# A change to a kernel

A Trainium2 kernel in raw Bass. Each change is traced through the code before it is run; then its result is given, and at the end why.

## The inputs

From the reference program:

~~~python
D_MODEL = 1024
BATCH = 1
SEQ = 256
DEPTH = 1
N_META = 16
SSD_EXPAND = 2
D_INNER = SSD_EXPAND * D_MODEL
SSD_HEADDIM = 64
SSD_HEADS = D_INNER // SSD_HEADDIM
SSD_GROUPS = 4
SSD_HPG = SSD_HEADS // SSD_GROUPS
D_STATE = 128
CONV_K = 4
CONV_DIM = D_INNER + 2 * SSD_GROUPS * D_STATE
CHUNK = 256
DT_MIN = 1e-3
DT_MAX = 1e-1
MLA_HEADS = 16
QK_NOPE = 64
QK_ROPE = 32
V_HEAD = 64
Q_LORA = 384
KV_LORA = 256
ROPE_THETA = 10000.0
Q_BLOCK = 128
N_EXPERTS = 32
TOP_K = 4
D_EXPERT = D_MODEL
SWIGLU_ALPHA = 1.702
SWIGLU_LIMIT = 7.0
MOE_BLOCK = 256
EPS = 1e-5
MLA_EPS = 1e-6
IN_SPLITS = [
    D_INNER,
    D_INNER + CONV_DIM,
    D_INNER + CONV_DIM + SSD_HEADS,
    D_INNER + CONV_DIM + SSD_HEADS + Q_LORA,
    D_INNER + CONV_DIM + SSD_HEADS + Q_LORA + KV_LORA + QK_ROPE,
]
IN_COLS = IN_SPLITS[-1] + 2 * D_MODEL
kernel_name = "meta_ssd_mla_gated_moe_block"
~~~

The reference program's inputs, by name, type and shape:

~~~text
x: float32 [1, 256, 1024]
meta_tokens: float32 [16, 1024]
norm_mix: float32 [1, 1024]
w_in: float32 [1, 1024, 7872]
conv_w: float32 [1, 4, 3072]
conv_b: float32 [1, 3072]
dt_bias: float32 [1, 32]
a_log: float32 [1, 32]
d_skip: float32 [1, 32]
ssd_norm: float32 [1, 2048]
w_ssd_out: float32 [1, 2048, 1024]
q_norm: float32 [1, 384]
w_uq: float32 [1, 384, 1536]
kv_norm: float32 [1, 256]
w_ukv: float32 [1, 256, 2048]
w_o: float32 [1, 1024, 1024]
w_out: float32 [1, 1024, 1024]
norm_ffn: float32 [1, 1024]
w_router: float32 [1, 1024, 32]
b_router: float32 [1, 32]
w_mlp1: float32 [1, 32, 1024, 2048]
b_mlp1: float32 [1, 32, 2048]
w_mlp2: float32 [1, 32, 1024, 1024]
b_mlp2: float32 [1, 32, 1024]
norm_final: float32 [1024]
~~~

## The kernel

This version passes the check below. Parts that the changes do not touch are left out, as marked.

~~~python
import concourse.bass as bass
from concourse import mybir
from contextlib import ExitStack
# ... lines 4 to 10 stand in the diff
P = 128
D = 1024
KD = D // P
NMETA, SEQ = 16, 256
NB = 3
L = NMETA + SEQ
# ... lines 17 to 24 left out
NOPE, ROPE, VH = 64, 32, 64
QH = NOPE + ROPE
QL, KVL = 384, 256
KQ, KKV = QL // P, KVL // P
E = 32
TOPK = 4
DE = 1024
SLOTS = 64
EPS, MLA_EPS = 1e-5, 1e-6
ALPHA, LIMIT = 1.702, 7.0
NEG = -1.0e30
# ... lines 36 to 47 left out
SLOT_OF = {"dkv": 0, "qa": 1, "B": 2, "C": 0, "uq0": 1, "uq1": 2, "ukv": 0, "xs0": 1, "xs1": 2, "xs2": 1, "xs3": 2, "z0": 1}
# ... lines 49 to 52 left out
NSLOT, SLOT = 6, 4096
# ... lines 54 to 67 left out
def meta_ssd_mla_moe(nc, x, meta, slabs, vecs, rows, w1, b1, w2, b2, out):
    ctx = ExitStack()
    with ctx:
        def sb(name, cols, dt=F32):
            return ctx.enter_context(nc.sbuf_tensor(name, [P, cols], dt))
        IN_WORK = NSLOT * SLOT
        overlays, end = {}, 0
        with ExitStack() as lent:
            for name, at, n in [("hn_lo", 3 * SLOT, KD * L), ("AT_hi", 3 * SLOT + 3072, SEQ),
# ... lines 77 to 80 left out
                if at > end:
                    lent.enter_context(nc.sbuf_tensor(f"before_{name}", [P, at - end], F32))
                overlays[name] = lent.enter_context(nc.sbuf_tensor(name, [P, n], F32R))
                end = at + n
        ring = sb("ring", NSLOT * SLOT)
        work = sb("work", WORK)
        vec = sb("vec", VEC_COLS)
        shifted = sb("shifted", 2 * P)
        ident = shifted[:, P - NMETA:2 * P - NMETA]
        ones = sb("ones", P)
# ... lines 91 to 100 stand in the diff
            return work[:, at:at + n]
        def sm(at, n):
            return small[:, at:at + n]
        def v(name, i=0, n=None):
            a, b = VEC[name]
            return vec[:, a + i:(b if n is None else a + i + n)]
# ... lines 107 to 116 left out
        R = 13824
# ... lines 118 to 120 left out
        PAIR = 2 * QH
# ... lines 122 to 148 left out
        ysq = w(R + 4096, 1024).rearrange("p (i t) -> p i t", i=4)
# ... lines 150 to 152 left out
        rstd_g, tmp_g = w(R + 6656, GROUPS * 256), w(R + 7680, GROUPS * 256)
        gt = w(3072, 4096).rearrange("p (c t) -> p c t", c=16)
        mT = w(7168, 2048).rearrange("p (k t) -> p k t", k=KD)
        mtmp = w(11264, 512).rearrange("p (i t) -> p i t", i=2)
        xres = w(9216, 2048).rearrange("p (b d) -> p b d", b=2)
        h1 = xres
# ... lines 159 to 165 stand in the diff
        b2all = w(2048, 512)
        xg = w(3072, 512)
        xgT = w(3584, 512).rearrange("p (j t) -> p j t", j=4)
# ... lines 169 to 177 left out
        hot = w(24832, 128).rearrange("p (b s) -> p b s", b=2)
        bsel = w(24960, SLOTS)
        pw = w(25024, 2)
# ... lines 181 to 185 left out
        rsx, rsk, rsq = sm(8, 3), sm(11, 3), sm(14, 2)
        dtv, dta, dt = sm(16, 96), sm(112, 96), sm(208, 96)
        dA, As = sm(304, 96), sm(400, 96)
        AT = sm(496, 256)
        negA = sm(752, 32)
        rmax, nmax = sm(784, 2), sm(786, 4).rearrange("p (i b) -> p i b", i=2)
        rsum = sm(790, 4).rearrange("p (i b) -> p i b", i=2)
        rinv = sm(794, 2)
        kr = w(R + 6912, 192).rearrange("p (i b r) -> p i b r", i=4, b=NB)
# ... lines 195 to 202 stand in the diff
        ssh4 = sm(560, 4).rearrange("p (b n) -> p b n", b=2)
        PW = sm(624, 132).rearrange("p (i e) -> p i e", i=4)
        ssh, rsh, cmax = sm(796, 2), sm(798, 2), sm(800, 1)
        nrt = sm(801, 3)
        rsxq = sm(804, 2)
        def sem(name):
            return ctx.enter_context(nc.semaphore(name))
# ... lines 210 to 213 left out
        xres_in, rows_in, bias_in = sem("xres_in"), sem("rows_in"), sem("bias_in")
# ... lines 215 to 236 left out
        xtr_done, xdt_ready = sem("xtr_done"), sem("xdt_ready")
        ssdy_done, ssdy_read, y2_ready, ysq_ready = sem("ssdy_done"), sem("ssdy_read"), sem("y2_ready"), sem("ysq_ready")
        ysum_ready, gsum_done, gsum_read, yn_ready = sem("ysum_ready"), sem("gsum_done"), sem("gsum_read"), sem("yn_ready")
# ... lines 240 to 246 stand in the diff
        moe_zero, moe_step = sem("moe_zero"), sem("moe_step")
        hot_ready, hotw_ready, bsel_ready = sem("hot_ready"), sem("hotw_ready"), sem("bsel_ready")
        gather_done, xg_ready, xg_trans, xgT_ready = sem("gather_done"), sem("xg_ready"), sem("xg_trans"), sem("xgT_ready")
# ... lines 250 to 260 left out
        def slab(name):
            at = SLOT_OF[name] * SLOT
# ... lines 263 to 292 left out
        def _(sp):
# ... lines 294 to 306 left out
            def load_w1(e, k, odd):
                buf, arrival = (w1_odd, w1_odd_in) if odd else (w1_sb, w1_in)
                sp.dma_start(buf[k], w1[bass.ds(e * D + k * P, P), :]).then_inc(arrival[k], 16)
# ... lines 310 to 344 left out
            sp.wait_ge(xn_ready, 4)
            load_w1(1, 6, True)
            sp.wait_ge(h1_squared, 4)
# ... lines 348 to 360 left out
            sp.wait_ge(count_ready, 1)
# ... lines 362 to 378 left out
        def _(pool):
            steps = 0
            def link(ins):
                nonlocal steps
                steps += 1
                ins.then_inc(pool_step, 1)
                pool.wait_ge(pool_step, steps)
            link(pool.memset(shifted[:, :], 0.0))
            pool.affine_select(out=shifted[:, :], in_=shifted[:, :], pattern=[[-1, 2 * P]], compare_op=ALU.not_equal, fill=1.0,
                               base=P - NMETA, channel_multiplier=1).then_inc(consts_ready, 1)
# ... lines 389 to 393 left out
            pool.tensor_tensor(ident2[:, :], ident[:, 0:E + 1], ident[:, E:2 * E + 1], ALU.add)
            link(pool.memset(ones[:, :], 1.0))
            link(pool.memset(tri[:, :], 1.0))
            link(pool.affine_select(out=tri[:, 0:P], in_=tri[:, 0:P], pattern=[[1, P]], compare_op=ALU.is_ge, fill=0.0,
                                    base=0, channel_multiplier=-1))
# ... lines 399 to 407 stand in the diff
                link(pool.tensor_scalar(ztanh[:, c % 2, :], ztanh[:, c % 2, :], 1.0, None, ALU.add))
                if c:
                    pool.wait_ge(y2_ready, c)
# ... lines 411 to 413 left out
            pool.memset(PW[:, :, :], -1.0).then_inc(moe_zero, 1)
# ... lines 415 to 418 left out
            for i in range(2):
                pool.dma_start(b1all[i * E:(i + 1) * E, :].rearrange("e (j c) -> e j c", j=2),
                               b1.rearrange("e (j i c) -> e j i c", j=2, i=2)[:, :, i, :]).then_inc(bias_in, 16)
            for n in range(2):
                pool.dma_start(b2all[SLOTS + n * E:SLOTS + (n + 1) * E, :], b2[:, n * 512:(n + 1) * 512]).then_inc(bias_in, 16)
# ... lines 424 to 427 left out
            pool.dma_start(nf, rows[:, 0:D]).then_inc(rows_in, 16)
            for n in range(2):
                pool.dma_start(nfin[n], rows[:, D + n * 512:D + (n + 1) * 512]).then_inc(rows_in, 16)
            pool.wait_ge(merged, 2 * KD)
            pool.memset(wpad[:, :, :], 0.0).then_inc(moe_zero, 1)
            pool.wait_ge(rows_in, 48)
            for b in range(2):
                for n in range(2):
# ... lines 436 to 444 stand in the diff
            for b in ORDER:
                n = BLOCKS[b][1]
                a.wait_ge(x_in[b], 16 if b else 32)
                a.activation(junk[0:n, b, :], xtok[0:n, b, :], ACT.Square, accum_out=ssx[0:n, b:b + 1]).then_inc(x_squared, 1)
# ... lines 449 to 452 left out
            def hn_hi_of(i):
                a.wait_ge(hnN_ready, i + 1)
                a.activation(hn_hi[:, 4 * i:4 * i + 4, :], hnN[:, 4 * i:4 * i + 4, :], ACT.Copy).then_inc(hn_hi_ready, 1)
            def hi_of(p):
# ... lines 457 to 459 left out
                a.activation(split[p % NSPLIT][:, 0], piece(p), ACT.Copy).then_inc(hi_ready, 1)
            for i, b in enumerate(ORDER):
                ps = unit("dkv", b)
                n = BLOCKS[b][1]
                a.wait_ge(rsx_ready, i + 1)
                a.activation(junk2[0:n, b * KVL:(b + 1) * KVL], ps[0:n, HEADS_S:HEADS_S + KVL], ACT.Square,
                             scale=rsx[0:n, b:b + 1], accum_out=ssk[0:n, b:b + 1])
                a.activation(mid[0:n, b, :], ps[0:n, 0:DKV], ACT.Copy, scale=rsx[0:n, b:b + 1]).then_inc(proj_read, 1)
# ... lines 468 to 473 left out
            for b in range(2):
                ps = unit("qa", b + 1)
                a.activation(junk2[:, 768 + b * QL:768 + (b + 1) * QL], ps[:, 0:QL], ACT.Square,
                             scale=rsxq[:, b:b + 1], accum_out=ssq[:, b:b + 1])
                a.activation(qa[:, b, :], ps[:, 0:QL], ACT.Copy, scale=rsxq[:, b:b + 1]).then_inc(proj_read, 1)
            def conv_in(c):
                ps = unit("cv", c)
# ... lines 481 to 489 left out
                a.activation(conv[:, c % 3, :], ps[:, 0:L], ACT.Identity, scale=v("conv_w", 4 * c + 3, 1),
                             bias=v("conv_b", c, 1)).then_inc(proj_read, 1)
# ... lines 492 to 503 left out
            a.activation(dt[:, :], dta[:, :], ACT.Exp, scale=-1.0).then_inc(act_step, 1)
            a.activation(negA[:, :], v("a_log"), ACT.Exp).then_inc(act_step, 1)
            a.wait_ge(act_step, 2)
            a.activation(dta[:, :], dt[:, :], ACT.Ln, bias=1.0).then_inc(dt_ln, 1)
            a.wait_ge(latent_trans, 1)
            a.activation(kTh[NOPE:P, 0, :], bank[7][NOPE:P, 0:L], ACT.Copy).then_inc(kpeT_ready, 1)
            a.activation(kTh[0:NOPE, 1, :], bank[7][0:NOPE, 0:L], ACT.Copy).then_inc(kpeT_ready, 1)
# ... lines 511 to 517 left out
            for i in range(8):
                ps = unit("q", i)
                b, part = i % 2, i // 2
                a.activation(q_sb[:, b, part * QL:(part + 1) * QL], ps[:, 0:QL], ACT.Copy,
                             scale=float(QH) ** -0.5).then_inc(proj_read, 1)
            a.wait_ge(cum_read, 1)
            a.activation(AT_hi[:, :], AT[:, :], ACT.Copy).then_inc(AT_hi_ready, 1)
            a.wait_ge(dA_ready, 1)
            for i in range(6):
                ps = unit("v", i)
# ... lines 528 to 535 left out
            def exp_head(h):
                a.wait_ge(scores_read, h + 1)
                a.activation(probs[:, h % 2, 0, 0:L - P], probs[:, h % 2, 0, 0:L - P], ACT.Exp,
                             bias=nmax[:, h % 2, 0:1], accum_out=rsum[:, h % 2, 0:1])
                a.activation(probs[:, h % 2, 1, :], probs[:, h % 2, 1, :], ACT.Exp,
                             bias=nmax[:, h % 2, 1:2], accum_out=rsum[:, h % 2, 1:2]).then_inc(exp_done, 1)
            k_pair(0)
            exp_head(0)
            for h in range(MH):
# ... lines 545 to 550 left out
                if h and h % 2 == 0:
                    a.wait_ge(pv_done, h // 2)
                    a.activation(attn_hi[:, h // 2 - 1, :], bank[3][:, 0:SEQ], ACT.Copy).then_inc(attn_hi_ready, 1)
# ... lines 554 to 556 left out
                a.activation(pT[:, h % 2, 0:3 * P], bank[4][:, 0:3 * P], ACT.Copy).then_inc(pTa_ready, 1)
            tanh_of(8 + MH - 1)
            a.wait_ge(pv_done, KD)
            a.activation(attn_hi[:, KD - 1, :], bank[3][:, 0:SEQ], ACT.Copy).then_inc(attn_hi_ready, 1)
            def diff2_of(c):
# ... lines 562 to 564 left out
                for b, (lo, at) in enumerate(DECAY_AT):
                    col = b * HEADS_S + 2 * c + 1
                    last = a.activation(decay[:, c % 2, 1, at:at + SEQ - lo], bank[4][:, lo:SEQ], ACT.Relu,
                                        scale=-1.0, bias=As[:, col:col + 1])
                last.then_inc(diff2_ready, 1)
            def exp_decay(c):
# ... lines 571 to 573 left out
                a.activation(decay[:, c % 2, 1, :], decay[:, c % 2, 1, :], ACT.Exp, scale=-1.0).then_inc(decay_exp, 1)
            def squares_of(c):
# ... lines 576 to 578 left out
                a.activation(ysq[:, c % 4, :], y2T[:, c, :], ACT.Square, scale=0.5).then_inc(ysq_ready, 1)
# ... lines 580 to 582 left out
            def z_of(c):
                ps = unit("z", c)
# ... lines 585 to 587 left out
                a.activation(zcopy[:, c % 2, :], ps[:, 0:SEQ], ACT.Copy).then_inc(proj_read, 1)
# ... lines 589 to 599 left out
            for u in range(PSO - PG):
# ... lines 601 to 603 left out
                if stage == 3:
                    a.wait_ge(yn_ready, CHUNKS_PER_GROUP * (g + 1))
                    for c in range(CHUNKS_PER_GROUP * g, CHUNKS_PER_GROUP * (g + 1)):
                        a.activation(y2_hi[c], y2T[:, c, :], ACT.Copy).then_inc(y2_hi_ready, 1)
                if u < 16:
                    ps = unit("g", u)
                    a.activation(gt[:, u, :], ps[:, 0:SEQ], ACT.Tanh, scale=0.5).then_inc(proj_read, 1)
            for p in range(PSO + 2, len(PIECES)):
                hi_of(p)
            def square_half(b, n):
                a.wait_ge(h1_ready, 2 * b + n + 1)
                if b:
                    a.wait_ge(h1_squared, 2 * b + n - 1)
                a.activation(hsq[:, n, :], h1[:, b, n * 512:(n + 1) * 512], ACT.Square,
                             accum_out=ssh4[:, b, n:n + 1]).then_inc(h1_squared, 1)
            def xn_copy(b, n):
                a.wait_ge(xn_trans, 2 * b + n + 1)
                a.activation(xnT[:, b, 4 * n:4 * n + 4, :].rearrange("p k t -> p (k t)"), bank[2 * b + n][:, :],
# ... lines 622 to 629 stand in the diff
            square_half(1, 0)
# ... lines 631 to 644 stand in the diff
                def sig_of(t):
                    a.wait_ge(glu_ready, t + 1)
                    a.activation(act[:, :], glu[:, :], ACT.Tanh, scale=0.5 * ALPHA).then_inc(sig_ready, 1)
                def actT_of(t, actT=actT):
                    a.wait_ge(act_trans, t + 1)
                    a.activation(actT[:, :, :].rearrange("p j t -> p (j t)"), bank[7][:, :], ACT.Copy,
                                 scale=0.5).then_inc(actT_ready, 1)
                def ob_of(t, at=6):
                    a.wait_ge(down_done, t + 1)
                    a.activation(ob[:, :], bank[at][:, :], ACT.Copy).then_inc(ob_ready, 1)
                def step(t, gathers, routing):
                    actT_of(t)
                    if routing:
                        a.wait_ge(w_trans, 1)
                        a.activation(wTs[:, :], bank[7][:, 0:SEQ], ACT.Copy).then_inc(wT_ready, 1)
                    if gathers:
                        gathered(t + 3)
                        gatheredT(t + 3)
                    sig_of(t + 1)
# ... lines 664 to 671 stand in the diff
                step(t0, True, r is FIRST)
                with a.Fori(1, E - 2) as e:
# ... lines 674 to 684 stand in the diff
                    expert_round(r)
            for b in range(2):
                a.wait_ge(scattered, b + 1)
                for n in range(2):
                    if b:
                        a.wait_ge(h2_scaled, n + 1)
                    a.activation(hsq_end[:, b, n * 512:(n + 1) * 512], bank[2 * b + n][:, :], ACT.Square,
                                 accum_out=ssh4[:, b, n:n + 1]).then_inc(h2_squared, 1)
            a.wait_ge(rsh_ready, 1)
            for n in range(2):
                half = slice(n * 512, (n + 1) * 512)
                a.activation(fin[:, 1, half], fin[:, 1, half], ACT.Copy, scale=rsh[:, 1:2]).then_inc(y1_ready, 1)
# ... lines 697 to 700 left out
        def _(d):
            steps = 0
            def link(ins):
                nonlocal steps
                steps += 1
                ins.then_inc(dve_step, 1)
                d.wait_ge(dve_step, steps)
# ... lines 708 to 715 left out
            def rsqrt(y, val, tmp, done=None):
# ... lines 717 to 724 left out
                else:
                    last.then_inc(done, 1)
            def rsqrt_col(y, half, done):
                tmp = nrt[0:y.shape[0], 0:1]
                yi = y.bitcast(I32)
                link(d.tensor_scalar(yi, half.bitcast(I32), 1, None, ALU.logical_shift_right))
                link(d.tensor_scalar(yi, yi, -1.0, -554214945.0, ALU.mult, ALU.add))
                for i in range(3):
                    link(d.scalar_tensor_tensor(tmp, y, half, y, ALU.mult, ALU.mult))
                    last = d.scalar_tensor_tensor(y, tmp, -1.5, y, ALU.add, ALU.mult)
                    if i < 2:
                        link(last)
                last.then_inc(done, 1)
# ... lines 738 to 740 left out
            def rstd(dst, src, n, eps, done=None):
                cols = src.shape[1]
# ... lines 743 to 745 left out
            for i in range(6):
# ... lines 747 to 749 left out
                d.tensor_tensor(hnT[:, k:k + 4, t0:t0 + n], bank[i][:, 0:4 * n].rearrange("p (k t) -> p k t", k=4),
                                v("norm_mix", k, 4).unsqueeze(2).to_broadcast([P, 4, n]), ALU.mult).then_inc(hnT_ready, 1)
# ... lines 752 to 755 left out
            d.tensor_tensor(w_router, w_router, v("norm_ffn").unsqueeze(2).to_broadcast([P, KD, E]), ALU.mult).then_inc(wr_ready, 1)
# ... lines 757 to 761 left out
            for i in range(2):
                d.tensor_tensor(hnN[:, 4 * i:4 * i + 4, :], hnT[:, 4 * i:4 * i + 4, :],
                                bank[6][:, 0:L].unsqueeze(1).to_broadcast([P, 4, L]), ALU.mult).then_inc(hnN_ready, 1)
# ... lines 765 to 804 left out
            def silu_of(c):
                d.wait_ge(conv_tanh, c + 1)
                at = slice(NMETA, L) if 4 <= c < 8 else slice(0, L)
# ... lines 808 to 877 left out
            def max_head(h):
# ... lines 879 to 881 left out
                d.tensor_tensor_reduce(out=probs[:, h % 2, 0, 0:L - P], in0=bank[2][:, 0:L - P], in1=keymask[:, P:L],
                                       scale=1.0, scalar=NEG, op0=ALU.add, op1=ALU.max, accum_out=rmax[:, 0:1])
                link(d.tensor_tensor_reduce(out=probs[:, h % 2, 1, :], in0=bank[2][:, L - P:2 * L - P], in1=keymask[:, :],
                                            scale=1.0, scalar=NEG, op0=ALU.add, op1=ALU.max, accum_out=rmax[:, 1:2]))
# ... lines 886 to 924 left out
            def xdt_of(c):
                d.wait_ge(xtr_done, c + 1)
                d.tensor_tensor(xdt[:, c % 2, :, :].rearrange("p b (j t) -> p b j t", j=2),
                                bank[6][:, 0:NB * P].rearrange("p (b j t) -> p b j t", b=NB, j=2),
                                dt.rearrange("p (b h) -> p b h", b=NB)[:, :, 2 * c:2 * c + 2].unsqueeze(3)
                                .to_broadcast([P, NB, 2, VH]), ALU.mult).then_inc(xdt_ready, 1)
# ... lines 931 to 935 left out
            def var_group(g):
                d.wait_ge(gsum_done, CHUNKS_PER_GROUP // 2 * (g + 1))
                d.tensor_scalar(var_g[:, g * SEQ:(g + 1) * SEQ], bank[7][:, 0:SEQ], 1.0 / 512, EPS, ALU.mult,
                                ALU.add).then_inc(gsum_read, 1)
            def ysum_of(c):
                d.wait_ge(ysq_ready, c + 1)
                d.tensor_tensor(ysq[:, c % 4 - 1, :], ysq[:, c % 4 - 1, :], ysq[:, c % 4, :], ALU.add).then_inc(ysum_ready, 1)
# ... lines 943 to 946 left out
            for c in range(NX):
# ... lines 948 to 957 left out
                d.scalar_tensor_tensor(yv, xT[:, c, NMETA:L], v("d_skip", c, 1), bank[3 + 2 * (c % 2)][:, 0:SEQ], ALU.mult,
                                       ALU.add).then_inc(ssdy_read, 1)
# ... lines 960 to 973 left out
            for u in range(PSO - PG):
# ... lines 975 to 979 left out
                if stage is not None:
                    val, rs, tmp = (t[:, g * SEQ:(g + 1) * SEQ] for t in (var_g, rstd_g, tmp_g))
# ... lines 982 to 994 left out
            for m in range(KD):
# ... lines 996 to 999 left out
                link(d.scalar_tensor_tensor(mtmp[:, m % 2, :], gt[:, m, :], 1.0, bank[2 + m % 2][:, 0:SEQ], ALU.add, ALU.mult))
                d.tensor_tensor(mT[:, m, :], mT[:, m, :], mtmp[:, m % 2, :], ALU.add).then_inc(merged, 1)
            d.wait_ge(xres_in, 32)
            def residual_half(b, n):
                d.wait_ge(wout_done, 2 * b + n + 1)
                half = slice(n * 512, (n + 1) * 512)
                d.scalar_tensor_tensor(h1[:, b, half], bank[4 + 2 * n + b][:, :], 0.5, xres[:, b, half], ALU.mult,
# ... lines 1007 to 1035 stand in the diff
            rstd_block(0)
            residual_half(1, 0)
            top4(0)
            d.wait_ge(moe_zero, 1)
            weights(0)
            first_half(1)
            residual_half(1, 1)
            rstd_block(1)
# ... lines 1044 to 1061 stand in the diff
                    def link(ins):
                        nonlocal n
                        n = n + 1
                        ins.then_inc(moe_step, 1)
                        d.wait_ge(moe_step, n)
                    return link
                def again(done, t):
                    if not isinstance(t, int) or t > 0:
                        d.wait_ge(done, t)
                def pick(e, link, gathers):
                    again(hot_ready, t0 + e)
# ... lines 1073 to 1080 stand in the diff
                    d.wait_ge(up_done, t + 1)
                    for i in range(2):
                        hv = bank[4 + i][:, :].rearrange("p (f o) -> p f o", o=2)
# ... lines 1084 to 1096 left out
                    d.scalar_tensor_tensor(act[:, :], act[:, :], 1.0, lin[:, :], ALU.add, ALU.mult).then_inc(act_ready, 1)
# ... lines 1098 to 1111 left out
                def step(t, e, n, more, picks):
                    link = link_at(n)
                    swiglu(t, e, link, more)
                    weighted_hot(t, e, link)
# ... lines 1116 to 1142 stand in the diff
            for b, n in ((1, 0), (1, 1), (0, 0)):
                if b == 0:
                    d.wait_ge(h2_squared, 1)
# ... lines 1146 to 1148 left out
            link(d.tensor_tensor(ssh[:, :], ssh4[:, :, 0], ssh4[:, :, 1], ALU.add))
            rstd(rsh, ssh, D, EPS, rsh_ready)
            d.wait_ge(rsh_ready, 1)
            d.tensor_scalar(fin[:, 0, 0:512], fin[:, 0, 0:512], rsh[:, 0:1], None, ALU.mult).then_inc(y0_ready, 1)
            d.scalar_tensor_tensor(fin[:, 0, 512:D], bank[1][:, :], rsh[:, 0:1], nfin[1][:, :], ALU.mult, ALU.mult).then_inc(y0_ready, 1)
        @block.tensor
        def _(pe):
            def mm(o, lhsT, rhs, start=True, stop=True):
                return pe.matmul(o, lhsT, rhs, start=start, stop=stop)
# ... lines 1158 to 1182 left out
            for i, b in enumerate(ORDER):
                t0, n = BLOCKS[b]
                pe.wait_ge(hnT_ready, 2 * (i + 1))
                ps = bank[i % 2]
                if i >= 2:
                    ps = unit("dkv", b)
# ... lines 1189 to 1191 left out
                if i == 1:
# ... lines 1193 to 1196 left out
                    mm(bank[7][:, 0:2], shifted[0:NMETA, 0:P], rsx[0:NMETA, 1:3], False, True).then_inc(rsx_spread, 1)
            wsl = take("qa").rearrange("p (k n) -> p k n", k=KD)
            for b in (1, 2):
                ps = unit("qa", b)
# ... lines 1201 to 1203 left out
            def feature_unit(kind, i, p, t0):
                ps = unit(kind, i)
# ... lines 1206 to 1236 left out
            def chunk_products():
                pe.wait_ge(conv_fin, 8)
                pe.wait_ge(kpeT_ready, 2)
                for g in range(GROUPS):
                    ps = bank[4 + g]
# ... lines 1242 to 1244 left out
            for half in range(2):
                wsl = take(f"uq{half}").rearrange("p (k n) -> p k n", k=KQ)
                for i in range(4 * half, 4 * half + 4):
                    b, part = i % 2, (i // 2) % 2
                    ps = unit("q", i)
# ... lines 1250 to 1256 left out
            for i in range(6):
                (t0, m), n = BLOCKS[i // 2], i % 2
                ps = unit("v", i)
# ... lines 1260 to 1324 left out
            def acum_of(c):
# ... lines 1326 to 1328 left out
                for j in range(2):
                    half = slice(j * 2 * E, (j + 1) * 2 * E)
# ... lines 1331 to 1402 left out
            def h1_transposes(b, n):
# ... lines 1404 to 1407 left out
                last.then_inc(xn_trans, 1)
            def logits(b, n):
                if b == 0 and n == 0:
                    pe.wait_ge(wr_ready, 1)
                pe.wait_ge(xnT_ready, 2 * b + n + 1)
# ... lines 1413 to 1428 left out
            def keep_h1(b, n):
                return mm(bank[2 * b + n][:, :], ident[:, :], h1[:, b, n * 512:(n + 1) * 512], True, False)
# ... lines 1431 to 1433 left out
            keep_h1(1, 0)
            pe.wait_ge(mask_ready, 1)
            mm(bank[6][:, 0:E], tri[:, 0:P], mask[:, 0, :])
# ... lines 1437 to 1444 stand in the diff
                pe.wait_ge(actT_ready, 1)
                for b in range(2):
                    last = pe.transpose(bank[7][:, b * P:(b + 1) * P], wpad[:, b, :], ident[:, :])
                last.then_inc(w_trans, 1)
            def down_bias():
                pe.wait_ge(wT_ready, 1)
                pe.wait_ge(bias_in, 64)
                for b in range(2):
                    for n in range(2):
                        rows = slice(SLOTS + n * E, SLOTS + (n + 1) * E)
                        mm(bank[2 * b + n][:, :], wTs[rows, b * P:(b + 1) * P], b2all[rows, :], False, False)
            def gather(t):
                pe.wait_ge(hot_ready, t + 1)
                for b in range(2):
# ... lines 1459 to 1466 stand in the diff
            def act_transposes(t):
                pe.wait_ge(act_ready, t + 1)
                for j in range(4):
                    last = pe.transpose(bank[7][:, j * P:(j + 1) * P], act[:, j * P:(j + 1) * P], ident[:, :])
                last.then_inc(act_trans, 1)
            def scatter(t, scat=scat, stop=False):
                pe.wait_ge(ob_ready, t + 1)
                pe.wait_ge(scat_ready, t + 1)
                for b in range(2):
                    for n in range(2):
                        rows = slice(n * SLOTS, (n + 1) * SLOTS)
                        last = mm(bank[2 * b + n][:, :], scat[rows, b * P:(b + 1) * P], ob[rows, :], False, stop)
                    if stop:
                        last.then_inc(scattered, 1)
            def hot_transposes(t, to=6):
                pe.wait_ge(hotw_ready, t + 1)
# ... lines 1483 to 1505 stand in the diff
            def down(t, to=6, actT=actT, between=None):
                pe.wait_ge(actT_ready, t + 1)
                if between is None:
                    pe.wait_ge(scat_ready, t + 1)
                for k in range(KD):
                    if between is not None and k == 4:
                        between()
# ... lines 1513 to 1520 left out
            def expert_round(r):
                t0, pair0 = r * E, r * (E // 2)
                def step(t, pair, odd, gathers, scatters, routing):
                    def between(k):
                        if k == 2:
                            act_transposes(t)
                        elif k == 4:
                            if scatters:
                                scatter(t - 1, scat_last if t is t0 else scat)
                            hot_transposes(t)
                            if routing:
                                weights_trans()
                        elif k == 6 and gathers:
                            pe.wait_ge(actT_ready, t + 1)
                            if routing:
                                pe.wait_ge(wT_ready, 1)
                            gather(t + 2)
                    pe.wait_ge(up_read, t + 1)
                    up_bias(t + 1)
                    up(t + 1, pair, odd, between)
                    if gathers:
                        gather_trans(t + 2)
                    if routing:
                        down_bias()
                    if gathers:
                        down(t)
                    else:
# ... lines 1548 to 1570 stand in the diff
                    step(t0 + 2 * i + 1, pair0 + i + 1, 0, True, True, False)
                    step(t0 + 2 * i + 2, pair0 + i + 1, 1, True, True, False)
# ... lines 1573 to 1583 stand in the diff
                with pe.Fori(1, SEQ // SLOTS) as r:
                    expert_round(r)
                pe.wait_ge(ob_ready, E * (SEQ // SLOTS))
                pe.wait_ge(scat_ready, E * (SEQ // SLOTS))
# ... lines 1588 to 1608 left out
def pack_vectors(inp):
    import numpy as np
    def cols(a):
        return a.reshape(-1, P).T
    pos = np.arange(L, dtype=np.float32)
# ... lines 1614 to 1648 left out
~~~

## The check

Each version is built for the chip and then run in the instruction-level simulator with its race detector on. The run must end, and the outputs must be finite and agree with the reference within bounds. A version can fail by a data race, a semaphore race, a deadlock, NaN or inf, wrong values, a read of memory that it has not written, or a refusal by the build. The simulator fills memory that was never written with NaN and refuses most reads of bytes that still belong to an earlier tile.

## Change 1, to the kernel above

~~~diff
--- before.py
+++ after.py
@@ -4,7 +4,6 @@
 F32 = mybir.dt.float32
 F32R = mybir.dt.float32r
 I32 = mybir.dt.int32
-U32 = mybir.dt.uint32
 ALU = mybir.AluOpType
 ACT = mybir.ActivationFunctionType
 AX = mybir.AxisListType
@@ -91,10 +90,9 @@
         tri = sb("tri", L)
         keymask = sb("keymask", L)
         iota_slot = sb("iota_slot", SLOTS)
-        iota_e = sb("iota_e", E)
+        iota_slot1 = sb("iota_slot1", SLOTS)
         ident2 = sb("ident2", E + 1)
         small = sb("small", 808)
-        idx = sb("idx", 16, U32)
         cmax_i = sb("cmax_i", 1, I32)
         bank = [ctx.enter_context(nc.psum_tensor(f"bank{i}", [P, 512], F32)) for i in range(8)]
         def w(at, n):
@@ -159,7 +157,8 @@
         xn = w(R + 2048, 2048).rearrange("p (b d) -> p b d", b=2)
         xnT = w(4096, 2048).rearrange("p (b k t) -> p b k t", b=2, k=KD)
         hsq = w(3072, 1024).rearrange("p (i d) -> p i d", i=2)
-        chosen = w(R + 10752, 256).rearrange("p (b j e) -> p b j e", b=2, j=TOPK)
+        ex = w(R + 10752, 64).rearrange("p (b e) -> p b e", b=2)
+        rest = w(R + 10816, 64).rearrange("p (b e) -> p b e", b=2)
         nf = w(11776, 1024)
         nfin = [w(19968, 512), w(25032, 512)]
         b1all = w(2048, 1024)
@@ -195,8 +194,8 @@
         wTs = sm(208, 256)
         lg = sm(16, 64).rearrange("p (b e) -> p b e", b=2)
         mx8 = sm(80, 16).rearrange("p (b e) -> p b e", b=2)
-        idxf = sm(96, 16).rearrange("p (b e) -> p b e", b=2)
-        e4 = sm(112, 8).rearrange("p (b e) -> p b e", b=2)
+        root = sm(96, 1)
+        pos = sm(128, 64).rearrange("p (b e) -> p b e", b=2)
         nm4, s4, r4 = sm(120, 2), sm(122, 2), sm(124, 2)
         mask = sm(496, 64).rearrange("p (b e) -> p b e", b=2)
         rsn = sm(564, 2)
@@ -240,7 +239,8 @@
         out_done, merged = sem("out_done"), sem("merged")
         wout_done, h1_ready, h1_squared, xn_ready = sem("wout_done"), sem("h1_ready"), sem("h1_squared"), sem("xn_ready")
         h1_kept, wr_ready = sem("h1_kept"), sem("wr_ready")
-        xn_trans, xnT_ready, xn_scaled = sem("xn_trans"), sem("xnT_ready"), sem("xn_scaled")
+        half_ready, low_gathered, xgT_low_ready, root_ready, root_table = sem("half_ready"), sem("low_gathered"), sem("xgT_low_ready"), sem("root_ready"), sem("root_table")
+        xn_trans, xnT_ready = sem("xn_trans"), sem("xnT_ready")
         rsn_ready, mask_ready, w_trans = sem("rsn_ready"), sem("mask_ready"), sem("w_trans")
         logits_done, top_ready, top_exp, route_ready = sem("logits_done"), sem("top_ready"), sem("top_exp"), sem("route_ready")
         pos_done, wT_ready, count_ready = sem("pos_done"), sem("wT_ready"), sem("count_ready")
@@ -399,9 +399,9 @@
             link(pool.memset(keymask[:, :], 0.0))
             link(pool.affine_select(out=keymask[:, L - P:L], in_=keymask[:, L - P:L], pattern=[[-1, P]],
                                     compare_op=ALU.is_ge, fill=NEG, base=0, channel_multiplier=1))
-            link(pool.iota(iota_slot[:, :], pattern=[[1, SLOTS]], base=0, channel_multiplier=0,
-                           allow_small_or_imprecise_dtypes=True))
-            pool.iota(iota_e[:, :], pattern=[[1, E]], base=0, channel_multiplier=0,
+            pool.iota(iota_slot1[:, :], pattern=[[1, SLOTS]], base=1, channel_multiplier=0,
+                      allow_small_or_imprecise_dtypes=True)
+            pool.iota(iota_slot[:, :], pattern=[[1, SLOTS]], base=0, channel_multiplier=0,
                       allow_small_or_imprecise_dtypes=True).then_inc(consts_ready, 1)
             for c in range(NX):
                 pool.wait_ge(proj_read, U["z", c] + 1)
@@ -436,9 +436,6 @@
                     half = slice(n * 512, (n + 1) * 512)
                     pool.wait_ge(h1_ready, 2 * b + n + 1)
                     pool.tensor_tensor(xn[:, b, half], h1[:, b, half], nf[:, half], ALU.mult).then_inc(xn_ready, 1)
-                pool.wait_ge(xn_ready, 2 * b + 2)
-                pool.wait_ge(rsn_ready, b + 1)
-                pool.tensor_scalar(xn[:, b, :], xn[:, b, :], rsh[:, b:b + 1], None, ALU.mult).then_inc(xn_scaled, 1)
         @block.scalar
         def _(a):
             a.wait_ge(meta_zero, 1)
@@ -622,8 +619,7 @@
                              ACT.Copy).then_inc(xnT_ready, 1)
             def top_weights(b):
                 a.wait_ge(top_ready, b + 1)
-                a.activation(e4[:, b, :], mx8[:, b, 0:TOPK], ACT.Exp, bias=nm4[:, b:b + 1],
-                             accum_out=s4[:, b:b + 1]).then_inc(top_exp, 1)
+                a.activation(ex[:, b, :], lg[:, b, :], ACT.Exp, bias=nm4[:, b:b + 1]).then_inc(top_exp, 1)
             square_half(0, 0)
             square_half(0, 1)
             xn_copy(0, 0)
@@ -631,14 +627,19 @@
             xn_copy(0, 1)
             xn_copy(1, 0)
             top_weights(0)
+            a.activation(root, ones[:, 0:1], ACT.Sqrt).then_inc(root_table, 1)
             square_half(1, 1)
+            a.wait_ge(root_table, 1)
+            a.wait_ge(h1_squared, 4)
+            a.wait_ge(half_ready, 2)
+            a.activation(root, ssh4[:, 1, 1:2], ACT.Sqrt, scale=1.0 / D, bias=ssh[:, 1:2]).then_inc(root_ready, 1)
             xn_copy(1, 1)
             top_weights(1)
             def gathered(n):
                 a.wait_ge(gather_done, n)
                 a.activation(xg[:, :], bank[7][:, :], ACT.Copy).then_inc(xg_ready, 1)
             def gatheredT(n):
-                a.wait_ge(xg_trans, n)
+                a.wait_ge(xg_trans, n - 1)
                 a.activation(xgT[:, :, :].rearrange("p j t -> p (j t)"), bank[7][:, :], ACT.Copy).then_inc(xgT_ready, 1)
             def expert_round(r):
                 t0 = r * E
@@ -664,8 +665,14 @@
                     if not gathers:
                         actT_of(t + 1, actT_last)
                     ob_of(t)
-                gathered(t0 + 1)
-                gatheredT(t0 + 1)
+                if r is FIRST:
+                    for half, done, ready in ((0, low_gathered, xgT_low_ready), (1, gather_done, xgT_ready)):
+                        cols = slice(half * SLOTS, (half + 1) * SLOTS)
+                        a.wait_ge(done, 1)
+                        a.activation(xgT[:, :, cols], bank[7 - half][:, 0:4 * SLOTS].rearrange("p (j t) -> p j t", j=4), ACT.Copy).then_inc(ready, 1)
+                else:
+                    gathered(t0 + 1)
+                    gatheredT(t0 + 1)
                 gathered(t0 + 2)
                 gatheredT(t0 + 2)
                 sig_of(t0)
@@ -674,11 +681,11 @@
                     step(t0 + e, True, False)
                 step(t0 + E - 2, False, False)
                 if r is FIRST:
+                    a.wait_ge(count_ready, 1)
                     cm.append(a.value_load(cmax_i[0:1, 0:1], min_val=0, max_val=SEQ))
                 ob_of(t0 + E - 1, 4)
             FIRST = 0
             cm = []
-            a.wait_ge(count_ready, 1)
             expert_round(FIRST)
             with a.If(cm[0] > SLOTS):
                 with a.Fori(1, SEQ // SLOTS) as r:
@@ -1007,29 +1014,38 @@
                                        ALU.add).then_inc(h1_ready, 1)
             def first_half(b):
                 d.wait_ge(h1_squared, 2 * b + 1)
-                link(d.tensor_scalar(ssh[:, b:b + 1], ssh4[:, b, 0:1], 0.5 / D, 0.5 * EPS, ALU.mult, ALU.add))
+                d.tensor_scalar(ssh[:, b:b + 1], ssh4[:, b, 0:1], 1.0 / D, EPS, ALU.mult, ALU.add).then_inc(half_ready, 1)
             def rstd_block(b):
                 d.wait_ge(h1_squared, 2 * (b + 1))
-                link(d.scalar_tensor_tensor(ssh[:, b:b + 1], ssh4[:, b, 1:2], 0.5 / D, ssh[:, b:b + 1], ALU.mult, ALU.add))
-                rsqrt_col(rsh[:, b:b + 1], ssh[:, b:b + 1], rsn_ready)
+                d.wait_ge(half_ready, b + 1)
+                y, tmp = rsh[:, b:b + 1], nrt[:, 0:1]
+                if b:
+                    d.wait_ge(root_ready, 1)
+                link(d.scalar_tensor_tensor(ssh[:, b:b + 1], ssh4[:, b, 1:2], 1.0 / D, ssh[:, b:b + 1], ALU.mult, ALU.add))
+                if b:
+                    link(d.reciprocal(y, root))
+                    link(d.scalar_tensor_tensor(tmp, y, ssh[:, b:b + 1], y, ALU.mult, ALU.mult))
+                    link(d.tensor_scalar(tmp, tmp, -0.5, 1.5, ALU.mult, ALU.add))
+                    d.tensor_tensor(y, tmp, y, ALU.mult).then_inc(rsn_ready, 1)
+                else:
+                    link(d.tensor_scalar(ssh[:, b:b + 1], ssh[:, b:b + 1], 0.5, None, ALU.mult))
+                    rsqrt_col(y, ssh[:, b:b + 1], rsn_ready)
             def top4(b):
                 d.wait_ge(logits_done, b + 1)
                 d.wait_ge(rsn_ready, b + 1)
                 link(d.scalar_tensor_tensor(lg[:, b, :], bank[4 + b][:, 0:E], rsh[:, b:b + 1], v("b_router"), ALU.mult, ALU.add))
                 link(d.max(mx8[:, b, :], lg[:, b, :]))
-                link(d.max_index(idx[:, 8 * b:8 * b + 8], mx8[:, b, :], lg[:, b, :]))
-                link(d.tensor_copy(idxf[:, b, :], idx[:, 8 * b:8 * b + 8]))
-                link(d.tensor_tensor(chosen[:, b, :, :], iota_e[:, :].unsqueeze(1).to_broadcast([P, TOPK, E]),
-                                     idxf[:, b, 0:TOPK].unsqueeze(2).to_broadcast([P, TOPK, E]), ALU.is_equal))
-                d.tensor_reduce(mask[:, b, :], chosen[:, b, :, :].rearrange("p j e -> p e j"), AX.X, ALU.add).then_inc(mask_ready, 1)
+                link(d.memset(mx8[:, b, TOPK:8], -NEG))
+                link(d.match_replace(out=rest[:, b, :], in_to_replace=mx8[:, b, :], in_values=lg[:, b, :], imm_value=NEG))
+                d.tensor_scalar(mask[:, b, :], rest[:, b, :], NEG, None, ALU.is_equal).then_inc(mask_ready, 1)
                 d.tensor_scalar(nm4[:, b:b + 1], mx8[:, b, 0:1], -1.0, None, ALU.mult).then_inc(top_ready, 1)
             def weights(b):
                 d.wait_ge(top_exp, b + 1)
+                d.wait_ge(mask_ready, b + 1)
+                link(d.tensor_tensor(ex[:, b, :], ex[:, b, :], mask[:, b, :], ALU.mult))
+                link(d.tensor_reduce(s4[:, b:b + 1], ex[:, b, :], AX.X, ALU.add))
                 link(d.reciprocal(r4[:, b:b + 1], s4[:, b:b + 1]))
-                link(d.tensor_scalar(e4[:, b, :], e4[:, b, :], r4[:, b:b + 1], None, ALU.mult))
-                link(d.tensor_tensor(chosen[:, b, :, :], chosen[:, b, :, :],
-                                     e4[:, b, :].unsqueeze(2).to_broadcast([P, TOPK, E]), ALU.mult))
-                link(d.tensor_reduce(PW[:, 2 + b, 0:E], chosen[:, b, :, :].rearrange("p j e -> p e j"), AX.X, ALU.add))
+                link(d.tensor_scalar(PW[:, 2 + b, 0:E], ex[:, b, :], r4[:, b:b + 1], None, ALU.mult))
             residual_half(0, 0)
             residual_half(0, 1)
             first_half(0)
@@ -1044,18 +1060,23 @@
             top4(1)
             d.wait_ge(pos_done, 1)
             ps = bank[6][:, 0:2 * E].rearrange("p (b e) -> p b e", b=2)
-            link(d.tensor_tensor(PW[:, 0:2, 0:E], ps, mask[:, :, :], ALU.mult))
-            link(d.tensor_scalar(PW[:, 0:2, 0:E], PW[:, 0:2, 0:E], -1.0, None, ALU.add))
+            link(d.tensor_tensor(pos[:, :, :], ps, mask[:, :, :], ALU.mult))
+            def first_pick():
+                for b in range(2):
+                    last = d.tensor_scalar(hot[:, b, :], iota_slot1[:, :], pos[:, b, 0:1], rsh[:, b:b + 1], ALU.is_equal, ALU.mult)
+                last.then_inc(hot_ready, 1)
+                link(d.tensor_scalar(PW[:, 0:2, 0:E], pos[:, :, :], -1.0, None, ALU.add))
             def routing():
                 d.wait_ge(pos_done, 2)
-                link(d.tensor_reduce(cmax[:, :], bank[5][:, 0:E], AX.X, ALU.max))
+                link(d.tensor_reduce(cmax[:, :], bank[6][:, SEQ:SEQ + E], AX.X, ALU.max))
                 d.tensor_copy(cmax_i[:, :], cmax[:, :]).then_inc(count_ready, 1)
                 weights(1)
                 d.wait_ge(moe_zero, 2)
                 d.tensor_copy(wpad[:, :, SLOTS:P].rearrange("p b (n e) -> p b n e", n=2),
                               PW[:, 2:4, 0:E].unsqueeze(2).to_broadcast([P, 2, 2, E])).then_inc(route_ready, 1)
             LINKS = 3
-            PER_ROUND = 3 + (E - 2) * LINKS + 2 * (LINKS - 1)
+            FIRST_ROUND = 1 + (E - 2) * LINKS + 2 * (LINKS - 1)
+            PER_ROUND = FIRST_ROUND + 2
             def expert_round(r, first):
                 t0 = r * E
                 def link_at(n):
@@ -1073,8 +1094,8 @@
                     link(d.tensor_copy(pw[:, :], PW[:, 0:2, bass.ds(e, 1)].rearrange("p i o -> p (i o)")))
                     if gathers is not None:
                         d.wait_ge(gather_done, gathers)
-                    d.tensor_scalar(hot[:, 0, :], iota_slot[:, :], pw[:, 0:1], None, ALU.is_equal)
-                    d.tensor_scalar(hot[:, 1, :], iota_slot[:, :], pw[:, 1:2], None, ALU.is_equal).then_inc(hot_ready, 1)
+                    d.tensor_scalar(hot[:, 0, :], iota_slot[:, :], pw[:, 0:1], rsh[:, 0:1], ALU.is_equal, ALU.mult)
+                    d.tensor_scalar(hot[:, 1, :], iota_slot[:, :], pw[:, 1:2], rsh[:, 1:2], ALU.is_equal, ALU.mult).then_inc(hot_ready, 1)
                 def select(e):
                     d.tensor_copy(bsel[:, :], ident2[:, bass.ds(e, 1)].to_broadcast([P, SLOTS])).then_inc(bsel_ready, 1)
                 def swiglu(t, e, link, more):
@@ -1116,27 +1137,28 @@
                     if picks:
                         pick(e + 2, link, t + 2)
                     scat_of(t, not more)
-                n0 = r * PER_ROUND
+                n0 = 0 if first else (r - 1) * PER_ROUND + FIRST_ROUND + 1
+                at = n0 + (1 if first else 2)
                 if first:
-                    pick(0, link_at(n0), None)
+                    first_pick()
                     select(0)
-                    pick(1, link_at(n0 + 1), 1)
+                    pick(1, link_at(n0), 1)
                     routing()
                 else:
                     pick(0, link_at(n0), t0)
                     select(0)
                     pick(1, link_at(n0 + 1), t0 + 1)
-                step(t0, 0, n0 + 2, True, True)
+                step(t0, 0, at, True, True)
                 with d.Fori(1, E - 2) as e:
-                    step(t0 + e, e, e * LINKS + (n0 + 2), True, True)
-                step(t0 + E - 2, E - 2, n0 + 2 + (E - 2) * LINKS, True, False)
-                step(t0 + E - 1, E - 1, n0 + 2 + (E - 2) * LINKS + 2, False, False)
+                    step(t0 + e, e, e * LINKS + at, True, True)
+                step(t0 + E - 2, E - 2, at + (E - 2) * LINKS, True, False)
+                step(t0 + E - 1, E - 1, at + (E - 2) * LINKS + 2, False, False)
             expert_round(0, True)
             cm = d.value_load(cmax_i[0:1, 0:1], min_val=0, max_val=SEQ)
             with d.If(cm > SLOTS):
                 with d.Fori(1, SEQ // SLOTS) as r:
                     d.tensor_scalar(PW[:, 0:2, 0:E], PW[:, 0:2, 0:E], -float(SLOTS), None, ALU.add).then_inc(moe_step, 1)
-                    d.wait_ge(moe_step, r * PER_ROUND)
+                    d.wait_ge(moe_step, (r - 1) * PER_ROUND + (FIRST_ROUND + 1))
                     expert_round(r, False)
             d.wait_ge(rows_in, 48)
             d.wait_ge(scattered, 2)
@@ -1437,8 +1459,6 @@
             mm(bank[6][:, E:2 * E], ones[:, :], mask[:, 0, :], True, False)
             pe.wait_ge(mask_ready, 2)
             mm(bank[6][:, E:2 * E], tri[:, 0:P], mask[:, 1, :], False, True).then_inc(pos_done, 1)
-            mm(bank[5][:, 0:E], ones[:, :], mask[:, 0, :], True, False)
-            mm(bank[5][:, 0:E], ones[:, :], mask[:, 1, :], False, True).then_inc(pos_done, 1)
             keep_h1(1, 1).then_inc(h1_kept, 1)
             def weights_trans():
                 pe.wait_ge(route_ready, 1)
@@ -1459,8 +1479,19 @@
                     for j in range(2):
                         last = mm(bank[7][j * SLOTS:(j + 1) * SLOTS, :], hot[:, b, :], xn[:, b, j * 512:(j + 1) * 512], b == 0, b == 1)
                 last.then_inc(gather_done, 1)
+            def gather_first():
+                pe.wait_ge(hot_ready, 1)
+                for half, done in ((0, low_gathered), (1, gather_done)):
+                    for j in range(4):
+                        k = 4 * half + j
+                        for b in range(2):
+                            last = mm(bank[7 - half][:, j * SLOTS:(j + 1) * SLOTS], xn[:, b, k * P:(k + 1) * P], hot[:, b, :], b == 0, b == 1)
+                    last.then_inc(done, 1)
+            def counts():
+                mm(bank[6][:, SEQ:SEQ + E], ones[:, :], mask[:, 0, :], True, False)
+                mm(bank[6][:, SEQ:SEQ + E], ones[:, :], mask[:, 1, :], False, True).then_inc(pos_done, 1)
             def gather_trans(t):
-                pe.wait_ge(xg_ready, t + 1)
+                pe.wait_ge(xg_ready, t)
                 for j in range(4):
                     last = pe.transpose(bank[7][:, j * P:(j + 1) * P], xg[:, j * P:(j + 1) * P], ident[:, :])
                 last.then_inc(xg_trans, 1)
@@ -1483,23 +1514,28 @@
                 for b in range(2):
                     last = pe.transpose(bank[to][:, b * P:(b + 1) * P], hotw[:, b, :, :].rearrange("p i s -> p (i s)"), ident[:, :])
                 last.then_inc(scat_trans, 1)
-            def up_bias(t):
+            def up_bias(t, start=True):
                 pe.wait_ge(bsel_ready, t + 1)
                 for j in range(2):
                     for i in range(2):
                         mm(bank[4 + i][j * SLOTS:(j + 1) * SLOTS, :], bsel[i * E:(i + 1) * E, :],
-                           b1all[i * E:(i + 1) * E, j * 512:(j + 1) * 512], True, False)
-            def up(t, pair, odd, between):
-                pe.wait_ge(xgT_ready, t + 1)
+                           b1all[i * E:(i + 1) * E, j * 512:(j + 1) * 512], start, False)
+            def up(t, pair, odd, between, first=False):
+                if first:
+                    pe.wait_ge(xgT_low_ready, 1)
+                else:
+                    pe.wait_ge(xgT_ready, t + 1)
                 weights, arrival = (w1_odd, w1_odd_in) if odd else (w1_sb, w1_in)
                 for k in range(KD):
+                    if first and k == 4:
+                        pe.wait_ge(xgT_ready, 1)
                     between(k)
                     pe.wait_ge(arrival[k], 16 * (pair + 1))
                     for i in range(2):
                         for j in range(2):
                             last = mm(bank[4 + i][j * SLOTS:(j + 1) * SLOTS, :],
                                       xgT[:, k % 4, (k // 4) * SLOTS:(k // 4 + 1) * SLOTS],
-                                      weights[k][:, j * 1024 + i * 512:j * 1024 + (i + 1) * 512], False, k == KD - 1)
+                                      weights[k][:, j * 1024 + i * 512:j * 1024 + (i + 1) * 512], first and k == 0, k == KD - 1)
                     if k < KD - 1:
                         last.then_inc(up_used, 1)
                 last.then_inc(up_done, 1)
@@ -1548,23 +1584,26 @@
                         pe.wait_ge(scat_ready, t + 1)
                         down(t, between=lambda: last_transposes(t + 1))
                 def first_between(k):
+                    if r is FIRST and k == 2:
+                        counts()
+                        pe.wait_ge(bias_in, 64)
+                        up_bias(t0, False)
                     if k == 6:
                         gather(t0 + 1)
                 def last_transposes(t):
                     act_transposes(t)
                     pe.wait_ge(up_read, t + 1)
                     hot_transposes(t, 5)
-                gather(t0)
-                if r is not FIRST:
+                if r is FIRST:
+                    gather_first()
+                else:
+                    gather(t0)
                     pe.wait_ge(ob_ready, t0)
                     pe.wait_ge(up_read, t0)
                     pe.wait_ge(scat_ready, t0)
-                else:
-                    pe.wait_ge(bias_in, 64)
-                    pe.wait_ge(count_ready, 1)
-                up_bias(t0)
-                gather_trans(t0)
-                up(t0, pair0, 0, first_between)
+                    up_bias(t0)
+                    gather_trans(t0)
+                up(t0, pair0, 0, first_between, r is FIRST)
                 gather_trans(t0 + 1)
                 step(t0, pair0, 1, True, r is not FIRST, r is FIRST)
                 with pe.Fori(0, E // 2 - 2) as i:
@@ -1573,11 +1612,12 @@
                 step(t0 + E - 3, pair0 + E // 2 - 1, 0, True, True, False)
                 step(t0 + E - 2, pair0 + E // 2 - 1, 1, False, True, False)
                 if r is FIRST:
+                    pe.wait_ge(count_ready, 1)
                     cm.append(pe.value_load(cmax_i[0:1, 0:1], min_val=0, max_val=SEQ))
                 pe.wait_ge(up_read, t0 + E)
                 down(t0 + E - 1, 4, actT_last, lambda: scatter(t0 + E - 2))
             FIRST = 0
-            pe.wait_ge(xn_scaled, 2)
+            pe.wait_ge(xn_ready, 4)
             cm = []
             expert_round(FIRST)
             with pe.If(cm[0] > SLOTS):
~~~

### Trace

1. The diff, in order.
- Constants and tiles: `U32`, `idx`, `iota_e`, `chosen`, `idxf` and `e4` go. `iota_slot1`, `ex` (work 24576..24640), `rest` (24640..24704), `root` (small 96) and `pos` (small 128..192) come.
- Semaphores: `xn_scaled` goes; `half_ready`, `low_gathered`, `xgT_low_ready`, `root_ready`, `root_table` come.
- Pool: iota pair changed; scaling of `xn` by `rsh` removed.
- ACT: `ex` for all 32 experts; Sqrt into `root`; first gather copied from banks 7 and 6 into `xgT`; `xg_trans` count less one; `count_ready` wait moved later.
- DVE: `first_half`, `rstd_block`, `top4`, `weights`, `first_pick`, cmax from bank 6, new `moe_step` constants, `rsh` folded into `hot`.
- PE: counts move from bank 5 to `bank[6][:, SEQ:SEQ+E]`; `gather_first`; `up_bias` late in the first `up`.

2. Small tiles. `mx8` is 80..96, `root` 96, `nm4/s4/r4` 120..126, `pos` 128..192, `wTs` from 208: disjoint. `ex` and `rest` lie in the old `chosen` range 24576..24832, below `hot` at 24832. ACT now writes `ex`, but only after `top_ready`, which DVE raises after the point where it used to write `chosen`. Earlier users of that range are thus ordered at least as well as before.

3. Iotas. `iota_slot1` carries no increment; the next Pool instruction increments `consts_ready`. Each Q7 core does its share of the first before the second, and completion needs all eight cores. DVE reads it long after Pool's later `moe_zero`. No gap there.

4. Does the norm deadlock or race? DVE: `first_half(1)` waits `h1_squared` 3, raised by `square_half(1, 0)`, and raises `half_ready` to 2. ACT waits `root_table` 1, `h1_squared` 4, `half_ready` 2, then reads `ssh[:, 1:2]`; DVE overwrites that column only past `d.wait_ge(root_ready, 1)`. ACT's `top_weights(0)` precedes, and DVE's `weights(0)` needs only that. No cycle. The Newton step 1.5 - 0.5·y·s·y matches the full-scale `ssh`; block 0 halves `ssh` before `rsqrt_col`.

5. Top four. Slots 4..7 of `mx8` become 1e30, which matches no logit, so `match_replace` turns four logits into -1e30 and `is_equal` on the same immediate yields the mask. All links stand between dependent DVE instructions. `weights` waits `top_exp` and `mask_ready`, masks, sums and normalises: the same softmax over four.

6. Scaled `hot`. `pos` is 1-based where masked, 0 elsewhere, against `iota_slot1` from 1: the same one-hot. Two pointer scalars (`pos`, `rsh`) are both fp32. Could the scatter inherit `rsh`? The lines of `weighted_hot` are left out, but `pick(1)` has already overwritten `hot` and `pw` before step 0, so expert 0's scatter weights cannot come from them. PE's `xn_ready` 4 covers the unscaled `xn`.

7. `moe_step`. First round: one pick link plus 30·3 plus 2·2 = 95 = `FIRST_ROUND`. The subtraction makes 96, which the wait at r=1 asks. `n0` = 96, two picks, so `at` = 98. Round 1 ends at 96+2+94 = 192, the subtraction 193 = 97+96. Counts agree.

8. Gather counts. t=0 raises `gather_done` to 1 and `xgT_ready` to 1, not `xg_ready` or `xg_trans`. t=1: `gathered(2)` makes `xg_ready` 1, `gather_trans(1)` waits 1, `xg_trans` 1, `gatheredT(2)` waits 1, `xgT_ready` 2, and `up(1)` waits 2. At t=32: `xg_ready` 32, waits 32. Consistent. `pick(1)` overwrites `hot` after `gather_done` 1, raised by the last of the 16 matmuls; the Trainium skill says matmuls complete in program order.

9. First `up`. k=0 starts banks 4 and 5, `up_bias(t0, False)` adds at k=2, after `bias_in` 64 and `bsel_ready` 1. Rows 0..63 and 64..127 are different quadrants, so one start does not clear the other's bits. Logits in banks 4 and 5 were read before `mask_ready`. The old `count_ready` wait protected bank 5, which no longer holds counts. For bank 6, `hot_transposes(t0)` waits `hotw_ready`, later on DVE than the cmax read.

10. Layout: half 0 covers k 0..3 into bank 7, copied to `xgT[:, :, 0:64]`; half 1 covers k 4..7 into bank 6, copied to columns 64..128. `up` reads `(k // 4) * SLOTS`. Correct values. Bank 7 is rewritten at k=6 after `xgT_low_ready`.

11. Bank 6 in that window. ACT copies half 1 after `a.wait_ge(done, 1)` on `gather_done`, reading `bank[6][:, 0:256]`, and raises `xgT_ready`. PE: `up` waits only `xgT_low_ready` 1, raised before ACT's second copy. k=0, k=1, then `between(2)` runs `counts()`, writing `bank[6][:, 256:288]` on all 128 partitions. PE's `pe.wait_ge(xgT_ready, 1)` comes at `k == 4`. Does anything else order the copy before `counts()`? The waits in between are `arrival[0]` and `arrival[1]`, DMA semaphores; the waits for `bias_in` and `bsel_ready` come after `counts()` and concern Pool and DVE. Nothing involves ACT's second copy.

12. Are disjoint columns enough? The Trainium skill's PSUM page says two engines on one bank and quadrant at once raise a collision even at disjoint columns, and that guarding must be by bank and quadrant. The old code kept counts in bank 5 while DVE read bank 6, and the ending even orders reads against reads (`h2_scaled`, `h2_squared`) on banks. DVE's `tensor_reduce` of bank 6 after `pos_done` 2 is likewise unordered with ACT's copy.

13. Timing could hide it: eight 512-column matmuls stand between, against a 256-column copy, so bytes would probably come out right. The order still does not exist.

14. Ranking: the bank-6 conflict between ACT's high-half copy and PE's `counts()` is the one open fault; counts, values and deadlock all closed. The forecast is a PSUM bank race, with the doubt that a check by bytes would let the disjoint columns through.

Verdict before the run: it fails with a data race (chance of passing: 33 in 100).

### Result

The version failed with a data race.

~~~text
PsumBankConflict: PSUM bank conflict (core 0): Activation READ(bank6) and the earlier PE WRITE(bank6) both use PSUM bank 6, partitions 0-31, and nothing orders them: the earlier instruction is PE instruction #2575 and engine Activation is only synchronized with PE instructions through #2565.
Prior Instruction I-6986 :  PE Matmult out=[dt.float32@bank6_set+256:[[512, 128], [1, 32]]] in=[dt.float32@small_set+528:[[808, 128], [1, 32]], dt.float32@ones_set:[[128, 128], [1, 128]]] start_tensor_calc=False stop_tensor_calc=True tile_size=(128, 128) tile_position=(0, 0)  update:S[pos_done]++1
Current Instruction I-2091 : ACT Activation wait:S[gather_done]>=1 out=[dt.float32@work_set+3648:[[25736, 128], [128, 4], [1, 64]]] in=[dt.float32@bank6_set:[[512, 128], [1, 256]], 0, 1, 0] func=ActivationFunctionType.Copy  update:S[xgT_ready]++1
~~~

## Trying a fix

Step 11 found this: PE #2575, writing `bank6_set+256` and raising `pos_done`, is the second matmul of `counts()`; the Activation reading `bank6_set` and raising `xgT_ready` is the high-half copy. The repair moves PE's `xgT_ready` wait to k == 2, ahead of `between(2)`, leaving PE's instruction order alone.

~~~diff
--- before.py
+++ after.py
@@ -1528,5 +1528,5 @@
                 weights, arrival = (w1_odd, w1_odd_in) if odd else (w1_sb, w1_in)
                 for k in range(KD):
-                    if first and k == 4:
+                    if first and k == 2:
                         pe.wait_ge(xgT_ready, 1)
                     between(k)
~~~

The wait stands before `between(k)`, so both matmuls of `counts()` follow ACT's copy, and DVE's `cmax` read follows them through `pos_done`. The columns used from k == 4 stay covered. The copy needs only `gather_done` 1, raised before `up`, so no cycle arises, and no count changes. The remaining doubt is a second fault which the first one hid, most likely in the reused tiles or in left-out lines. Chance of passing: 85 in 100.

The patched version passed the check.

The run confirms that an order between ACT's copy and `counts()` suffices for this check; the patched version was not run on a chip. The wait cures the fault and keeps the split gather, but the matmuls of k = 2 and 3 must now wait for the copy too. "needs only `gather_done` 1" is too narrow: in ACT's queue the copy also follows the waits on `low_gathered` and, in `top_weights(1)`, on `top_ready`. Both are met without anything from `up`, so there is still no cycle.

## Why change 1 failed

The rule is the Trainium skill's: a TensorE write and a ScalarE read together on one bank and quadrant raise `PSUM_COLLISION`, disjoint columns included. Before the change the first gather used only bank 7 and the counts lay in bank 5. Whether the two overlap on a chip was not run; the eight 512-column matmuls before `counts()` are no wait on the copy, so nothing forbids it.

The trace in hindsight. The forecast was right, by the real cause. Steps 11 and 12 decided it: the first found no wait between ACT's second copy and `counts()`, the second applied the bank-and-quadrant rule to disjoint columns. Recounted: 1 + 30·3 + 2·2 = 95 links, 16 gather matmuls, 8 matmuls before `counts()`.

The result settles step 14's doubt whether a check by bytes would let the columns through: the message names bank 6 and partitions 0-31, although the columns are disjoint. Step 12's second pair, DVE's reduce of bank 6 beside ACT's copy, is likely real here too, though the message does not name it; the patched version lacks it, since `pos_done` 2 then follows `xgT_ready`. Step 14 is therefore too narrow where it calls the conflict with `counts()` "the one open fault". Step 6 leaned partly on the left-out `weighted_hot`.

To carry over. When a change makes two engines use one PSUM bank on the same 32-partition quadrant, look for an order between the two accesses, even if the columns are disjoint. Here that is a wait on the evacuation's semaphore before the new write. A wait placed a few loop trips later does not cover it.
